# A change to a kernel

A Trainium2 kernel in Tile. Each change is traced through the code before it is run; then its result is given, and at the end why.

## The inputs

From the reference program:

~~~python
D_MODEL = 1024
BATCH = 1
SEQ = 1024
DEPTH = 1
N_NSA_HEADS = 8
NSA_KV_GROUPS = 2
NSA_HEAD_DIM = 64
CMP_LEN = 32
CMP_STRIDE = 16
CMP_HIDDEN = 256
SLC_BLOCK = 64
SLC_TOP_N = 16
WINDOW = 512
N_MLA_HEADS = 8
MLA_NOPE_DIM = 64
MLA_ROPE_DIM = 32
MLA_V_DIM = 64
MLA_Q_LORA = 256
MLA_KV_LORA = 128
ROPE_THETA = 10000.0
MIX_WIDTH = N_NSA_HEADS * NSA_HEAD_DIM + N_MLA_HEADS * MLA_V_DIM
D_FF = -(-8 * D_MODEL // (3 * 256)) * 256
D_PLE = 256
QBLK = 128
ALPHA = (2 * DEPTH) ** 0.25
BETA = (8 * DEPTH) ** -0.25
LN_EPS = 1e-5
RMS_EPS = 1e-6
NEG_INF = -1e30
FORCE_SCORE = 1e6
NSA_KV_W = NSA_KV_GROUPS * NSA_HEAD_DIM
IN_SPLITS = (N_NSA_HEADS * NSA_HEAD_DIM, NSA_KV_W, NSA_KV_W, NSA_KV_W, NSA_KV_W, NSA_KV_W, NSA_KV_W,
             3 * N_NSA_HEADS, MLA_Q_LORA, MLA_KV_LORA, MLA_ROPE_DIM)
D_IN = sum(IN_SPLITS)
kernel_name = 'hybrid_nsa_mla_deepnorm_block'
_first_inputs = setup_inputs
_narrow_inputs = setup_inputs
~~~

The reference program's inputs, by name, type and shape:

~~~text
x: float32 [1, 1024, 1024]
p: float32 [1, 1, 1024, 256]
w_in: float32 [1, 1024, 1720]
w_ck1: float32 [1, 2048, 256]
w_ck2: float32 [1, 256, 64]
pos_ck: float32 [1, 32, 64]
w_cv1: float32 [1, 2048, 256]
w_cv2: float32 [1, 256, 64]
pos_cv: float32 [1, 32, 64]
mla_q_norm: float32 [1, 256]
w_uq: float32 [1, 256, 768]
mla_kv_norm: float32 [1, 128]
w_ukv: float32 [1, 128, 1024]
w_out: float32 [1, 1024, 1024]
ln1_g: float32 [1, 1024]
ln1_b: float32 [1, 1024]
w_up: float32 [1, 1024, 5632]
w_down: float32 [1, 2816, 1024]
ln2_g: float32 [1, 1024]
ln2_b: float32 [1, 1024]
w_ple_gate: float32 [1, 1024, 1024]
w_ple: float32 [1, 256, 1024]
ln3_g: float32 [1, 1024]
ln3_b: float32 [1, 1024]
~~~

## The kernel

This version passes the check below. Parts that the changes do not touch are left out, as marked.

~~~python
import math
import numpy as np
import concourse.bass as bass
import concourse.tile as tile
from concourse import mybir
F32 = mybir.dt.float32
F32R = mybir.dt.float32r
AF = mybir.ActivationFunctionType
OP = mybir.AluOpType
PSUM = bass.MemoryType.PSUM
T = 1024
D = 1024
KT = D // 128
NB = T // 128
DH = 64
NCMP = 63
CSTEP = 16
HID = 256
WIN = 512
FF = 2816
NF = FF // 128
QL = 256
HM = 8
QKD = 96
ALPHA = 2.0 ** 0.25
LN_EPS = 1e-5
RMS_EPS = 1e-6
BIG = 1e33
LOWEST = 1e30
GELU_C = math.sqrt(2.0 / math.pi)
SLOTS = 43
HALVES = 12
DPAIRS = 11
SKEW = 6
PVLAG = 2
CDMA = 1
LATK = (1, 1)
LATQ = (2, 5)
LATV = ((-4, 18), (-1, 20), (-1, 20), (2, 22), (4, 24), (5, 26), (7, 27), (9, 28))
BATCH = ((0, 1), (1, 2), (2, 3), (3, 4))
LATW = (53, 64, 64, 104)
LATA = (67, 4, 1, 3, 4, 7)
LATZ = (109, 113, 117, 118, 121, 122, 125)
QORD = (tuple(range(8)), tuple(range(8))[::-1])
CORD = 12
CAHEAD = 2
OUTW = (3, 7, 9, 11, 13)
OUTD = 1
OUTE = ("pp", "ad", "ap", "pp", "ap", "pp", "pp", "pp")
LAG = 2
SLOT = T
def f(ap):
    return ap.bitcast(F32)
def build(tc, A, out, dbg=None, stop=None):
    with tc.tile_pool(name="sb", bufs=1) as sb, tc.tile_pool(name="dr", bufs=1, space=bass.MemoryType.DRAM) as dr:
        with tc.manual_schedule():
            body(tc, sb, dr, A, out, dbg, stop)
def body(tc, sb, dr, A, out, dbg, stop):
    nc = tc.nc
    pe, act, dve, pool = nc.tensor, nc.scalar, nc.vector, nc.gpsimd
    def dump(name, ap):
        if dbg is not None and name in dbg:
            nc.sync.dma_start(dbg[name], f(ap) if ap.dtype == F32R else ap)
    def slot(dt=F32, n=SLOT):
        return sb.tile([128, SLOT], dt, name="b", tag="b", bufs=SLOTS)[:, :n]
    def kslot(n, dt=F32R):
        return sb.tile([128, 64 + T], dt, name="kk", tag="kk", bufs=4)[:, :n]
    def hslot(dt=F32, n=512):
        return sb.tile([128, 512], dt, name="h", tag="h", bufs=HALVES)[:, :n]
    def small(shape, tag, bufs, dt=F32):
        return sb.tile(shape, dt, name=tag, tag=tag, bufs=bufs)
    psum = {}
    def banks_of(n):
        if psum:
            psum["pool"].release()
            psum.clear()
        if n:
            psum["pool"] = tc.alloc_tile_pool(name="ps", bufs=1, space=PSUM, reuse_waits="tile")
            psum["n"] = n
    def bank():
        return psum["pool"].tile([128, 512], F32, name="p", tag="p", bufs=psum["n"])
    banks_of(8)
    def hi(h, x, eng):
        if eng == "a":
            act.activation(h, x, AF.Copy)
        else:
            pool.tensor_scalar(h, x, 1.0, 1.0, op0=OP.mult, op1=OP.mult)
    def lo(h, l, x, eng):
        if eng == "d":
            dve.tensor_sub(l, x, f(h))
        else:
            pool.tensor_tensor(l, x, f(h), op=OP.subtract)
    def hi_lo(h, l, x, eng="ad"):
        hi(h, x, eng[0])
        lo(h, l, x, eng[1])
    def mm3(ps, ah, al, bh, bl, start, stop, more=False):
        pe.matmul(ps, ah, bh, start=start, stop=False, skip_group_check=more)
        pe.matmul(ps, ah, bl, start=False, stop=False, skip_group_check=more)
        pe.matmul(ps, al, bh, start=False, stop=stop, skip_group_check=more)
    def load_small(name, shape):
        t = sb.tile(shape, F32, name=name)
        nc.sync.dma_start(t, A[name])
        return t
# ... lines 104 to 110 left out
    def proj_item(ct):
        items.append((("T", ct), A["wT"][ct].rearrange("p k n -> p (k n)"), 1024, "pd"))
# ... lines 113 to 137 left out
    at = {"dma": 0, "split": 0, "limit": where[("uq", 0)]}
    def room(dt=F32, n=512):
        return hslot(dt, n) if n <= 512 else slot(dt, n)
    def fetch(to):
        while at["dma"] < min(to, at["limit"]):
            key, src, n, eng = items[at["dma"]]
            raw[key] = room(n=n)
            step = n if key[0] != "x" else 512
            for c in range(0, n, step):
                nc.sync.dma_start(raw[key][:, c:c + step], src[:, c:c + step])
            at["dma"] += 1
    def split(to):
        fetch(to)
        while at["split"] < min(to, at["limit"]):
            key, src, n, eng = items[at["split"]]
            r = raw.pop(key)
            h, l = room(F32R, n), room(F32R, n)
            step = n if key[0] != "x" else 512
            for c in range(0, n, step):
                hi_lo(h[:, c:c + step], l[:, c:c + step], r[:, c:c + step], eng)
            parts[key] = (h, l)
            at["split"] += 1
    def split_apart(key):
        def first():
            k, src, n, eng = items[at["split"]]
            assert k == key
            at["limit"] = max(at["limit"], at["split"] + 1)
            fetch(at["split"] + 1)
            parts[key] = room(F32R, n), room(F32R, n)
            hi(parts[key][0], raw[key], eng[0])
            at["split"] += 1
        def second():
            h, l = parts[key]
            lo(h, l, raw.pop(key), items[where[key]][3][1])
        return first, second
    def get(key, ahead=1, dma=3):
        i = where[key] + 1
        split(i + ahead)
        fetch(i + dma)
        return parts.pop(key)
# ... lines 178 to 187 left out
    ident = sb.tile([128, 128], F32, name="ident")
    half = sb.tile([128, 1], F32, name="half")
    gate = sb.tile([128, NB, 24], F32, name="gate")
    kpe = sb.tile([128, NB, 32], F32, name="kpe")
    rstd = sb.tile([128, 2, NB, 2], F32, name="rstd")
    dve.memset(half, -0.5)
    X = {}
# ... lines 195 to 210 left out
    def evac_b(tb, ps):
        t = lat[tb // 2][:, tb % 2, :]
        if tb % 2:
            act.activation(t, ps[:, :384], AF.Copy)
        else:
            dve.tensor_copy(t, ps[:, :384])
    natural("B", 384, evac_b, True)
    nc.sync.dma_start(ident, A["ident"])
    cs = load_small("cs", [128, NB, 64])
    def rms():
        for tb in range(NB):
            sq = hslot(n=QL)
            t = lat[tb // 2][:, tb % 2, :]
            act.activation(sq, t[:, :QL], AF.Square, scale=1.0 / 16.0, accum_out=rstd[:, 0, tb, 0:1])
            act.activation(sq[:, :128], t[:, QL:], AF.Square, accum_out=rstd[:, 0, tb, 1:2])
        dve.tensor_scalar(rstd[:, 0, :, 0], rstd[:, 0, :, 0], 1.0, RMS_EPS, op0=OP.mult, op1=OP.add)
        dve.tensor_scalar(rstd[:, 0, :, 1], rstd[:, 0, :, 1], 1.0 / 128, RMS_EPS, op0=OP.mult, op1=OP.add)
        pool.tensor_tensor(rstd[:, 1, :, :], rstd[:, 0, :, :],
                           half.rearrange("p (a b) -> p a b", a=1).to_broadcast([128, NB, 2]), op=OP.pow)
    VV = [[slot(F32R, T).rearrange("p (t b a d) -> p t b a d", t=4, b=2, a=2) for _ in range(2)] for g in range(2)]
    kg = hslot().rearrange("p (t n) -> p t n", t=NB)
    def evac_a(tb, ps):
        v = ps[:, :256].rearrange("p (b g d) -> p b g d", b=2, g=2)
        V = [VV[g][tb // 4][:, tb % 4] for g in range(2)]
        for g in range(2):
            act.activation(V[g][:, :, 0, :], v[:, :, g, :], AF.Copy)
        act.activation(kg[:, tb, :56], ps[:, 256:312], AF.Copy)
        for g in range(2):
            dve.tensor_sub(V[g][:, :, 1, :], v[:, :, g, :], f(V[g][:, :, 0, :]))
    rms()
    natural("A", 312, evac_a, False)
    def gates_rope():
        act.activation(gate, kg[:, :, 32:56], AF.Exp, scale=-1.0)
        t = hslot().rearrange("p (a t d) -> p a t d", a=2, t=NB)
        dve.tensor_mul(t[:, 0, :, :], kg[:, :, :32], cs[:, :, :32])
        dve.tensor_mul(t[:, 1, :, :16], kg[:, :, 16:32], cs[:, :, 32:48])
        dve.tensor_mul(t[:, 1, :, 16:], kg[:, :, :16], cs[:, :, 48:])
        dve.tensor_add(kpe, t[:, 0, :, :], t[:, 1, :, :])
        dve.tensor_scalar(gate, gate, 1.0, None, op0=OP.add)
        dve.reciprocal(gate, gate)
    gates_rope()
    QS = [None] * 8
    KS = [[None, None], [None, None]]
    KW = [[None, None], [None, None]]
    KC2 = [None, None]
    def evac_q(ct, t0, ps):
        ts = slice(t0, t0 + ps.shape[1])
        rows = [(slice(64 * o, 64 * o + 64), slice(64 - 64 * o, 128 - 64 * o)) for o in (0, 1)]
        sc = [-0.125 * 2.0 ** (2 * ct + o + 1) for o in (0, 1)]
        if t0 == 0:
            QS[2 * ct:2 * ct + 2] = [slot(F32R, T), slot(F32R, T)]
        Q = QS[2 * ct:2 * ct + 2]
        for q, (r, r2), s in zip(Q, rows, sc):
            act.activation(q[r, ts], ps[r, :], AF.Copy, scale=s)
        for q, (r, r2), s in zip(Q, rows, sc):
            dve.scalar_tensor_tensor(q[r2, ts], ps[r, :], s, f(q[r, ts]), op0=OP.mult, op1=OP.subtract)
    def evac_k(K, off):
        def go(ct, t0, ps):
            ts = slice(off + t0, off + t0 + 512)
            if t0 == 0:
                for g in (0, 1):
                    K[g] = [kslot(off + T) if off else slot(F32R, T) for _ in range(2)]
            rows = [(slice(64 * g, 64 * g + 64), slice(64 - 64 * g, 128 - 64 * g)) for g in (0, 1)]
            for i in (0, 1):
                for (h, l), r in zip(K, rows):
                    act.activation(h[r[i], ts], ps[r[0], :], AF.Copy)
            for i in (0, 1):
                for (h, l), r in zip(K, rows):
                    dve.tensor_sub(l[r[i], ts], ps[r[0], :], f(h[r[0], ts]))
        return go
    def evac_c(i):
        def go(ct, t0, ps):
            if t0 == 0:
                KC2[i] = slot(n=T).rearrange("p (g u) -> p g u", g=2)
            us = slice(t0 // 2, t0 // 2 + 256)
            for g in (0, 1):
                src = ps[64 * g:64 * g + 64, :].rearrange("p (u two) -> p two u", two=2)
                for par in (0, 1):
                    dst = KC2[i][64 * par:64 * par + 64, g, us]
                    if par:
                        dve.tensor_copy(dst, src[:, par, :])
                    else:
                        act.activation(dst, src[:, par, :], AF.Copy)
        return go
    def proj_t(ct, evac, between=None, n=512):
        wh, wl = get(("T", ct), 0)
# ... lines 297 to 309 left out
    VC = sb.tile([128, 2, 2, DH], F32R, name="VC")
    blks = {}
    def comp_blk(i, j0):
        js = slice(j0, j0 + 4)
        blk, bh, bl = hslot(n=4 * N2), hslot(F32R, 4 * N2), hslot(F32R, 4 * N2)
        b4 = blk.rearrange("p (j g c) -> p j g c", j=4, g=2)
        for g in range(2):
# ... lines 317 to 319 left out
            dve.tensor_tensor(b4[:, :, g, :], src,
                              cpos[i][:, js].rearrange("p (j o) -> p j o", o=1).to_broadcast([128, 4, NCMP]),
                              op=OP.add)
        hi_lo(bh, bl, blk, "ad")
        blks[i, j0] = bh, bl
    phs = [None, None]
    csteps = [(i, j0) for i in range(2) for j0 in range(0, CSTEP, 4)]
    def comp_prep(n):
        if n < len(csteps):
            i, j0 = csteps[n]
            comp_blk(i, j0)
            split(where["kv"[i], j0] + 1)
    def comp_mm(i):
        def go(q):
            if q == 0:
                phs[i] = bank()
            j0 = 4 * q
            wh, wl = get(("kv"[i], j0), 0, CDMA)
            bh, bl = blks.pop((i, j0))
            for j in range(4):
                bs = slice(j * N2, j * N2 + N2)
                ws = slice(j * HID, j * HID + HID)
                mm3(phs[i][:N2, :HID], bh[:, bs], bl[:, bs], wh[:, ws], wl[:, ws],
                    j0 + j == 0, j0 + j == CSTEP - 1)
            comp_prep(4 * i + q + CAHEAD)
        return go
    def comp_act(ph):
        u = slot(n=4 * HID).rearrange("p (a n) -> p a n", a=4)[:N2]
        p = ph[:N2, :HID]
        act.activation(u[:, 0, :], p, AF.Square)
        dve.tensor_scalar(u[:, 1, :], u[:, 0, :], 0.044715 * GELU_C, GELU_C, op0=OP.mult, op1=OP.add)
        dve.tensor_mul(u[:, 2, :], p, u[:, 1, :])
        act.activation(u[:, 3, :], u[:, 2, :], AF.Tanh)
        dve.tensor_scalar(u[:, 3, :], u[:, 3, :], 0.5, 0.5, op0=OP.mult, op1=OP.add)
        dve.tensor_mul(u[:, 0, :], u[:, 3, :], p)
        return u[:, 0, :]
    def comp_tr(u):
        hh, hl = hslot(F32R, 256), hslot(F32R, 256)
        pt = bank()
        for m in range(2):
            pe.transpose(pt[:, m * 128:m * 128 + N2], u[:, m * 128:m * 128 + 128], ident[:N2, :N2])
        src = pt[:, :256].rearrange("p (m c) -> p m c", m=2)[:, :, :N2].rearrange("p m (g c) -> p m g c", g=2)
        for z in (hh, hl):
            dve.memset(f(z).rearrange("p (n c) -> p n c", c=64)[:, :, 63:], 0.0)
        h4, l4 = [z.rearrange("p (m g c) -> p m g c", m=2, g=2) for z in (hh, hl)]
        for m in range(2):
            act.activation(h4[:, m, :, :NCMP], src[:, m], AF.Copy)
            dve.tensor_sub(l4[:, m, :, :NCMP], src[:, m], f(h4[:, m, :, :NCMP]))
        return hh, hl
    def ahead(key):
        return lambda q: split(where[key] + 1) if q == 0 else None
# ... lines 371 to 383 left out
    for g in range(2):
        act.activation(KS[g][0][:, :64], pk[:, g * 64:g * 64 + 64], AF.Copy)
        dve.tensor_sub(KS[g][1][:, :64], pk[:, g * 64:g * 64 + 64], f(KS[g][0][:, :64]))
    (hh, hl), (w2h, w2l) = hv, (w2h[:, 256:], w2l[:, 256:])
# ... lines 388 to 393 left out
    for g in range(2):
        src = pv[:64, g * 64:g * 64 + 64]
        for r in (slice(0, 64), slice(64, 128)):
            act.activation(VC[r, g, 0, :], src, AF.Copy)
            dve.tensor_sub(VC[r, g, 1, :], src, f(VC[:64, g, 0, :]))
    proj_t(2, evac_q, ahead(("T", 3)))
# ... lines 400 to 407 left out
    MX = {}
    def mix_tile(part, tb):
        if (part, tb // 2) not in MX:
            MX[part, tb // 2] = slot(n=T).rearrange("p (t k q) -> p t k q", t=2, k=4)
        return MX[part, tb // 2][:, tb % 2]
    def fused(W, ps, bias, scale, m):
        dve.tensor_tensor_reduce(out=W, in0=ps, in1=bias, op0=OP.add, op1=OP.min, scale=scale, scalar=LOWEST,
                                 accum_out=m)
    def qk_mm(ps, terms, c0, c1):
        for i, (q, k) in enumerate(terms):
            pe.matmul(ps, q, k[:, c0:c1], start=i == 0, stop=i == len(terms) - 1)
    def scores(W, n, terms, head, bias, scale, st, hbias=None, WH=None):
        S = psum["pool"].tile([128, 2, 512], F32, name="s", tag="s", bufs=2)
# ... lines 421 to 430 left out
                qk_mm(S[:, 0, :off + w], terms, 0, head + w)
            else:
                qk_mm(S[:, c, off:off + w], terms, head + c * w, head + c * w + w)
        if head:
            fused(WH, ph, hbias, scale, st[:, 0:1])
        m = st[:, 1:2] if head else st[:, 0:1]
        if nch == 1:
            fused(W[:, :n], S[:, 0, off:off + w], bias, scale, m)
        else:
            fused(W[:, :n].rearrange("p (c w) -> p c w", c=2), S[:, :, off:off + w],
                  bias.rearrange("p (c w) -> p c w", c=2), scale, m)
    class Unit:
        def __init__(self, n, head, gates, guard, qk):
            self.n, self.head, self.gates, self.guard, self._qk = n, head, gates, guard, qk
            self.k = 2 if head else 1
        def qk(self, G, i):
            k = self.k
            if G.st is None:
                G.st = small([128, 24], "st", 4)
            self.low, self.sum, self.inv = [G.st[:, (4 * z + i) * k:(4 * z + i + 1) * k] for z in range(3)]
            self.W = slot(n=self.n)
            self.WH = small([128, 64], "wh", 12) if self.head else None
            self.rows = [self.WH, self.W] if self.head else [self.W]
            self._qk(self)
        def ex(self):
            for m, w in enumerate(self.rows):
                act.activation(w, w, AF.Exp, bias=self.low[:, m:m + 1], scale=-1.0,
                               accum_out=self.sum[:, m:m + 1])
        def scale(self):
            for m, w in enumerate(self.rows):
                pool.tensor_scalar(w, w, self.inv[:, m:m + 1],
                                   self.gates[m], op0=OP.mult, op1=OP.mult)
    def nsa_unit(g, hh, qb, br):
        h = 4 * g + hh
        slope = 2.0 ** -(h + 1)
        k0 = max(0, qb - 4)
        n = 128 * (qb + 1) if br == 0 else 128 * (qb + 1 - k0)
        gt = gate[:, qb, 3 * h:3 * h + 3]
        def qk(u):
            q = QS[h][:, qb * 128:qb * 128 + 128]
            if br == 0:
                scores(u.W, n, [(q, KS[g][0]), (q, KS[g][1])], 64, Ds[:, T - n:], slope, u.low,
                       Dc[:, 56 - 8 * qb:120 - 8 * qb], u.WH)
            else:
                scores(u.W, n, [(q, KW[g][0][:, k0 * 128:]), (q, KW[g][1][:, k0 * 128:])], 0,
                       Dw[:, WIN + 128 - n:], slope, u.low)
        if br == 0:
            return Unit(n, True, [gt[:, 0:1], gt[:, 1:2]], qb == 0, qk)
        return Unit(n, False, [gt[:, 2:3]], False, qk)
    class Chain:
        def __init__(self, steps, fin):
            self.left, self.fin, self.bank = steps, fin, None
    class Group:
        def __init__(self, units, steps, chain):
            self.units, self.steps, self.chain, self.st = units, steps, chain, None
        def sm(self, i):
            for i0, i1 in BATCH:
                if i1 == i + 1:
                    us = self.units[i0:i1]
                    k = us[0].k
                    s, r = self.st[:, (4 + i0) * k:(4 + i1) * k], self.st[:, (8 + i0) * k:(8 + i1) * k]
                    if us[0].guard:
                        g = s.rearrange("p (u k) -> p u k", k=k)[:, :, 0:1]
                        dve.tensor_scalar(g, g, 1e-30, None, op0=OP.max)
                    dve.reciprocal(r, s)
                    for u in us:
                        u.scale()
    held = []
    def tr(G, s):
        col, rows, u0, v = G.steps[s]
        pt = bank()
        th = hslot(F32R)
        tl = hslot(F32R) if rows == 128 else None
        for i in range(u0, 4):
            u = G.units[i]
            pe.transpose(pt[:rows, i * 128:i * 128 + 128], u.WH if col < 0 else u.W[:, col:col + rows], ident)
        c = slice(u0 * 128, 512)
        if rows == 128:
            th, tl = th[:, c], tl[:, c]
            hi_lo(th, tl, pt[:, c])
        else:
            hi_lo(th[:64, c], th[64:, c], pt[:64, c])
            th = th[:, c]
        held.append((G.chain, v, c, th, tl))
        if s == len(G.steps) - 1:
            for u in G.units:
                u.W = u.WH = u.rows = None
    def pvm():
        ch, v, c, th, tl = held.pop(0)
        start = ch.bank is None
        if start:
            ch.bank = bank()
        ch.left -= 1
        v = v()
        pe.matmul(ch.bank[:, c], v, th, start=start, stop=tl is None and ch.left == 0)
        if tl is not None:
            pe.matmul(ch.bank[:, c], v, tl, start=False, stop=ch.left == 0)
        if ch.left == 0:
            ch.fin(ch.bank)
    def slices(G, nsl):
        n = len(G.steps)
        def sl(a, b):
            def go():
                for s in range(a, b):
                    tr(G, s)
                    while len(held) > PVLAG:
                        pvm()
            return go
        cut = [round(i * n / nsl) for i in range(nsl + 1)]
        return [sl(a, b) for a, b in zip(cut[:-1], cut[1:])]
    def fold(ps):
        t = hslot()[:64, :]
        act.activation(t, ps[64:128, :], AF.Copy)
        return t
    def nsa_fin(g, qb):
        def go(ps):
            t = fold(ps)
            pv4 = ps[:64, :].rearrange("p (a b q) -> p b a q", a=2, b=2)
            t4 = t.rearrange("p (a b q) -> p b a q", a=2, b=2)
            M = mix_tile(0, qb)
            for o in range(2):
                dve.tensor_add(M[64 * o:64 * o + 64, 2 * g:2 * g + 2, :], pv4[:, o], t4[:, o])
        return go
    def mla_fin(h, q0):
        def go(ps):
            t = fold(ps)
            r = slice(64 * (h % 2), 64 * (h % 2) + 64)
            for i in range(0, 4, 2):
                mix_tile(1, q0 + i)
                c = slice(i * 128, i * 128 + 256)
                dve.tensor_add(MX[1, (q0 + i) // 2][r, :, h // 2, :],
                               ps[:64, c].rearrange("p (t q) -> p t q", t=2),
                               t[:, c].rearrange("p (t q) -> p t q", t=2))
        return go
    M = {}
    SC = QKD ** -0.5
    def lat_fetch(key):
        def go():
            at["limit"] = where[key] + 1
            fetch(at["limit"])
        return go
    def lat_weights():
        M["wuq"] = [get(("uq", k), 0, 0) for k in range(2)]
        M["gq"] = load_small("gq", [128, 2])
        M["gkv"] = load_small("gkv", [128, 1])
        M["cT"] = (slot(F32R, T), slot(F32R, T))
    def lat_a(tb):
        def go():
            t = lat[tb // 2][:, tb % 2, :]
            pool.tensor_scalar(t[:, :QL], t[:, :QL], rstd[:, 1, tb, 0:1], 1.0, op0=OP.mult, op1=OP.mult)
            pool.tensor_scalar(t[:, QL:], t[:, QL:], rstd[:, 1, tb, 1:2], 1.0, op0=OP.mult, op1=OP.mult)
        return go
    def lat_b(tb):
        def go():
            t = lat[tb // 2][:, tb % 2, :]
            ts = slice(tb * 128, tb * 128 + 128)
            pt = bank()
            for k in range(3):
                pe.transpose(pt[:, k * 128:k * 128 + 128], t[:, k * 128:k * 128 + 128], ident)
            qh, ql = [hslot(F32R, 256).rearrange("p (k n) -> p k n", k=2) for _ in range(2)]
            ch, cl = M["cT"]
            work = ((qh[:, 0, :], ql[:, 0, :], pt[:, :128], M["gq"][:, 0:1]),
                    (qh[:, 1, :], ql[:, 1, :], pt[:, 128:256], M["gq"][:, 1:2]),
                    (ch[:, ts], cl[:, ts], pt[:, 256:384], M["gkv"][:, 0:1]))
            for h, l, p, g in work:
                act.activation(h, p, AF.Copy, scale=g)
            for h, l, p, g in work:
                dve.scalar_tensor_tensor(l, p, g, f(h), op0=OP.mult, op1=OP.subtract)
            M["qc", tb] = qh, ql
        return go
    def rope(o, a, b):
        dve.tensor_mul(o, a, b)
    def lat_c(tb, i):
        def go():
            qh, ql = M["qc", tb]
            c4 = cs[:, tb, :].rearrange("p (o d) -> p o d", o=1)
            if tb % 2 == 0:
                M["qn", i, tb // 2] = slot(n=768).rearrange("p (t h d) -> p t h d", t=2, h=4)
            qn = M["qn", i, tb // 2][:, tb % 2]
            pq = bank()
            for k in range(2):
                wh, wl = M["wuq"][k]
                c = slice(i * 384, i * 384 + 384)
                mm3(pq[:, :384], qh[:, k, :], ql[:, k, :], wh[:, c], wl[:, c], k == 0, k == 1)
            act.activation(qn.rearrange("p h d -> p (h d)"), pq[:, :384], AF.Copy, scale=-SC)
            t = hslot(n=256).rearrange("p (a h d) -> p a h d", a=2, h=4)
            rope(t[:, 0, :, :], qn[:, :, 64:], c4[:, :, :32].to_broadcast([128, 4, 32]))
            rope(t[:, 1, :, :16], qn[:, :, 80:], c4[:, :, 32:48].to_broadcast([128, 4, 16]))
            rope(t[:, 1, :, 16:], qn[:, :, 64:80], c4[:, :, 48:].to_broadcast([128, 4, 16]))
            dve.tensor_add(qn[:, :, 64:], t[:, 0, :, :], t[:, 1, :, :])
            if i:
                M.pop(("qc", tb))
        return go
    def lat_pe(hf):
        def go():
            if hf == 0:
                M["wkv"] = get(("ukv", 0), 0, 0)
                M["k"] = [(slot(F32R, T), slot(F32R, T)) for _ in range(2)]
            pt = bank()
            for i in range(4):
                pe.transpose(pt[:32, i * 128:i * 128 + 128], kpe[:, 4 * hf + i, :], ident)
            ts = slice(hf * 512, hf * 512 + 512)
            (h0, l0), (h1, l1) = M["k"]
            for h in (h0, h1):
                act.activation(h[64:96, ts], pt[:32, :], AF.Copy)
            for l in (l0, l1):
                dve.tensor_sub(l[64:96, ts], pt[:32, :], f(h0[64:96, ts]))
        return go
    def lat_tri():
        M["tri"] = slot(n=T)
        nc.sync.dma_start(M["tri"], A["tri"])
    def lat_v(b, tb):
        def go():
            if tb % 2 == 0:
                M["v", b, tb // 2] = slot(F32R, T).rearrange("p (t h a d) -> p t h a d", t=2, h=4, a=2)
            V = M["v", b, tb // 2]
            ts = slice(tb * 128, tb * 128 + 128)
            c = slice(512 + b * 256, 768 + b * 256)
            (wh, wl), (ch, cl) = M["wkv"], M["cT"]
            p = bank()
            mm3(p[:, :256], ch[:, ts], cl[:, ts], wh[:, c], wl[:, c], True, True)
            p4 = p[:, :256].rearrange("p (h d) -> p h d", h=4)
            act.activation(V[:, tb % 2, :, 0, :], p4, AF.Copy)
            dve.tensor_sub(V[:, tb % 2, :, 1, :], p4, f(V[:, tb % 2, :, 0, :]))
        return go
    def lat_k(h, hf):
        def go():
            (wh, wl), (ch, cl) = M["wkv"], M["cT"]
            c = slice(h * 64, h * 64 + 64)
            kh, kl = M["k"][h % 2]
            ts = slice(hf * 512, hf * 512 + 512)
            p = bank()
            mm3(p[:64, :], wh[:, c], wl[:, c], ch[:, ts], cl[:, ts], True, True)
            act.activation(kh[:64, ts], p[:64, :], AF.Copy)
            dve.tensor_sub(kl[:64, ts], p[:64, :], f(kh[:64, ts]))
        return go
    def lat_q(h, hf):
        def go():
            if hf == 0:
                M["q", h] = (slot(F32R, T), slot(F32R, T))
            qh, ql = M["q", h]
            p = bank()
            for i in range(4):
                tb = 4 * hf + i
                pe.transpose(p[:QKD, i * 128:i * 128 + 128],
                             M["qn", h // 4, tb // 2][:, tb % 2, h % 4, :], ident)
            ts = slice(hf * 512, hf * 512 + 512)
            act.activation(qh[:QKD, ts], p[:QKD, :], AF.Copy)
            dve.tensor_sub(ql[:QKD, ts], p[:QKD, :], f(qh[:QKD, ts]))
        return go
    def mla_unit(h, qb):
        n = 128 * (qb + 1)
        def qk(u):
            (qh, ql), (kh, kl) = M["q", h], M["k"][h % 2]
            qs = slice(qb * 128, qb * 128 + 128)
            terms = [(qh[:QKD, qs], kh[:QKD, :]), (ql[:QKD, qs], kh[:QKD, :]), (qh[:QKD, qs], kl[:QKD, :])]
            scores(u.W, n, terms, 0, M["tri"][:, T - n:], 1.0, u.low)
        return Unit(n, False, [1.0], False, qk)
    def pipeline(groups, hooks):
        pend = []
        t = 0
        prev = None
        for gi, G in enumerate(groups):
            for i, u in enumerate(G.units):
                u.qk(G, i)
                if prev is not None:
                    prev[0].sm(prev[1])
                for hk in hooks.get((gi, i), []):
                    hk()
                while pend and pend[0][0] <= t:
                    pend.pop(0)[1]()
                u.ex()
                prev = G, i
                t += 1
            for k, s in enumerate(slices(G, 4)):
                pend.append((t + LAG + k, s))
        prev[0].sm(prev[1])
        while pend:
            pend.pop(0)[1]()
        while held:
            pvm()
    groups = []
    for g in range(2):
        for qb in QORD[g]:
            k0 = max(0, qb - 4)
            chain = Chain(2 * qb + 3 - k0, nsa_fin(g, qb))
            for br in range(2):
                units = [nsa_unit(g, hh, qb, br) for hh in range(4)]
                def val(br, g, kb):
                    return lambda: VV[g][kb // 4][:, kb % 4, br, :, :].rearrange("p a d -> p (a d)")
                if br == 0:
                    steps = [(128 * kb, 128, 0, val(0, g, kb)) for kb in range(qb + 1)]
                    steps.append((-1, 64, 0, lambda g=g: VC[:, g, :, :].rearrange("p a d -> p (a d)")))
                    groups.append(Group(units, steps, chain))
                else:
                    steps = [(128 * (kb - k0), 128, 0, val(1, g, kb)) for kb in range(k0, qb + 1)]
                    groups.append(Group(units, steps, chain))
    hooks = {}
    def hook(gi, i, fn):
        hooks.setdefault((gi, i), []).append(fn)
    def lv(h, kb):
        return lambda: M["v", h // 4, kb // 2][:, kb % 2, h % 4, :, :].rearrange("p a d -> p (a d)")
    NG = len(groups)
    def at_unit(n, fn):
        hook(n // 4, n % 4, fn)
    at_unit(LATW[0], lat_fetch(("uq", 1)))
    for key, n in zip((("uq", 0), ("uq", 1), ("ukv", 0)), LATW[1:4]):
        for k, fn in enumerate(split_apart(key)):
            at_unit(n + k, fn)
    at_unit(LATA[0], lat_weights)
    for tb in range(NB):
        n, a, b, c, d = [LATA[0] + round(tb * LATA[1])] + list(LATA[2:])
        at_unit(n + a, lat_a(tb))
        at_unit(n + b, lat_b(tb))
        at_unit(n + c, lat_c(tb, 0))
        at_unit(n + d, lat_c(tb, 1))
    at_unit(LATW[3] - 5, lat_fetch(("ukv", 0)))
    for n, fn in zip(LATZ, (lat_pe(0), lat_pe(1), lat_k(0, 0), lat_k(0, 1), lat_q(0, 0), lat_q(0, 1), lat_tri)):
        at_unit(n, fn)
    for tb in range(NB):
        for b, n in enumerate(LATV[tb]):
            hook(NG + n // 4, n % 4, lat_v(b, tb))
    for h in range(HM):
        if h:
            for hf in range(2):
                hook(NG + 2 * h - 2 + LATK[hf] // 4, LATK[hf] % 4, lat_k(h, hf))
                hook(NG + 2 * h - 2 + LATQ[hf] // 4, LATQ[hf] % 4, lat_q(h, hf))
        for q0 in ((0, 4) if h + 1 < HM else (4, 0)):
            steps = [(kb * 128, 128, max(0, kb - q0), lv(h, kb)) for kb in range(q0 + 4)]
            groups.append(Group([mla_unit(h, q0 + i) for i in range(4)], steps, Chain(q0 + 4, mla_fin(h, q0))))
    hook(NG + 2 * HM - 4, 0, lat_fetch(("out", 0)))
    for k, n in enumerate(OUTW):
        a, b = split_apart(("out", k))
        for z, m in ((a, n), (b, n + OUTD)):
            hook(NG + 2 * HM - 4 + m // 4, m % 4, z)
        if k + 1 < len(OUTW):
            hook(NG + 2 * HM - 4 + n // 4, n % 4, lat_fetch(("out", k + 1)))
    if stop == 1:
        groups = groups[:NG]
    pipeline(groups, hooks)
    M.clear()
    banks_of(8)
    if stop == 1 or stop == 2:
        for part in range(stop):
            for tb in range(NB):
                dump(f"MX{part}{tb}", mix_tile(part, tb))
        banks_of(0)
        return
    class Stats:
        def __init__(self, x):
            self.x, self.s, self.n = x, small([128, 24], "ls", 4), 0
        def add(self, c0, c1):
            self.n += 6
            dve.bn_stats(self.s[:, self.n:self.n + 6], self.x[:, c0:c1])
        def done(self):
            s = self.s
            dve.bn_aggr(s[:, 0:2], s[:, 6:6 + self.n])
            dve.tensor_scalar(s[:, 2:3], s[:, 1:2], LN_EPS, None, op0=OP.add)
            pool.tensor_tensor(s[:, 3:4], s[:, 2:3], half, op=OP.pow)
            return s[:, 0:1], s[:, 3:4], s[:, 4:5]
    def norm_a(x, st=None):
        if st is None:
            st = Stats(x)
            for c in (0, 512):
                st.add(c, c + 512)
        mean, rs, nm = st.done()
        pool.tensor_scalar(nm, mean, -1.0, rs, op0=OP.mult, op1=OP.mult)
        act.activation(x, x, AF.Identity, scale=rs, bias=nm)
    def norm_b(x, gb, eng="p"):
        dve.tensor_mul(x, x, gb[0])
        if eng == "p":
            pool.tensor_tensor(x, x, gb[1], op=OP.add)
        else:
            dve.tensor_add(x, x, gb[1])
    def load_ln(i):
        r = []
        for n in (f"ln{i}_g", f"ln{i}_b"):
            t = slot(n=D)
            a = A[n]
            nc.sync.dma_start(t, bass.AP(tensor=a.tensor, offset=a.offset, ap=[[0, 128], [1, D]]))
            r.append(t)
        return r
    tail = where["p", 0]
    at["limit"] = tail
    ln = load_ln(1)
    WO = [get(("out", k), 0, 2) for k in range(KT)]
    acc = [None] * NB
    XR, MH = {}, {}
    x1d = [dr.tile([128, D], F32, name=f"x1d{tb}") for tb in range(NB)]
    def out_load(tb):
        XR[tb] = slot(n=D)
        nc.sync.dma_start(XR[tb], A["x"][tb * 128:tb * 128 + 128, :])
    def out_split(tb):
        mh, ml = slot(F32R, T), slot(F32R, T)
        for part in range(2):
            c = slice(part * 512, part * 512 + 512)
            hi_lo(mh[:, c], ml[:, c], mix_tile(part, tb).rearrange("p k q -> p (k q)"))
        MH[tb] = mh, ml
    def out_proj(tb):
        mh, ml = MH.pop(tb)
        xr = XR.pop(tb)
        acc[tb] = slot(n=D)
        halves = [slice(c, c + 512) for c in (0, 512)]
        ps = [bank(), bank()]
        todo = [(k, c) for c in range(2) for k in range(KT)]
        if tb == NB - 1:
            todo.sort()
        for k, c in todo:
            ks = slice(k * 128, k * 128 + 128)
            mm3(ps[c], mh[:, ks], ml[:, ks], WO[k][0][:, halves[c]], WO[k][1][:, halves[c]], k == 0, k == KT - 1)
        st = Stats(acc[tb])
        for c in range(2):
            a = acc[tb][:, halves[c]]
            dve.scalar_tensor_tensor(a, xr[:, halves[c]], ALPHA, ps[c], op0=OP.mult, op1=OP.add)
            st.add(c * 512, c * 512 + 512)
        mean, rs, nm = st.done()
        pool.tensor_scalar(nm, mean, -1.0, rs, op0=OP.mult, op1=OP.mult)
        return rs, nm
    XQ = {}
    BF = [[None, None], [None, None]]
    TX = {}
    def tr_x1(tb):
        hf, q = tb // 4, tb % 4
        two = None if hf == 0 else kslot(T, F32)
        for b in range(2):
            p = bank()
            for i in range(4):
                k = 4 * b + i
                pe.transpose(p[:, i * 128:i * 128 + 128], acc[tb][:, k * 128:k * 128 + 128], ident)
            if hf == 0:
                if q % 2 == 0:
                    BF[b][q // 2] = slot(n=T)
                d = BF[b][q // 2][:, q % 2 * 512:q % 2 * 512 + 512]
            else:
                d = two[:, b * 512:b * 512 + 512]
            act.activation(d, p, AF.Copy)
            TX[tb, "22" if hf and b else ("11", "21")[b] if hf == 0 else "12"] = d
    def t_sums(tb):
        b11, b21, b12, b22 = TX[tb - 4, "11"], TX[tb - 4, "21"], TX.pop((tb, "12")), TX[tb, "22"]
        t2 = hslot()
        dve.tensor_sub(b11, b12, b11)
        dve.tensor_sub(t2, b22, b11)
        TX.update({(tb, "t1"): b11, (tb, "t2"): t2, (tb, "t3"): b12, (tb, "t4"): b21})
        if tb < NB - 2:
            t_more(tb, pool)
    def t_more(tb, eng):
        b12, b21, b22, t2 = [TX[tb, nm] for nm in ("t3", "t4", "22", "t2")]
        eng.tensor_tensor(b12, b22, b12, op=OP.subtract)
        eng.tensor_tensor(b21, b21, t2, op=OP.subtract)
    def put(tb, nm):
        q = tb % 4
        if nm not in XQ:
            XQ[nm] = [[slot(F32R, T).rearrange("p (k t) -> p k t", k=2) for _ in range(2)] for _ in range(2)]
        x3 = TX[tb, nm].rearrange("p (k t) -> p k t", k=4)
        dst = [[a[:, :, q * 128:q * 128 + 128] for a in XQ[nm][kp]] for kp in range(2)]
        for kp in range(2):
            act.activation(dst[kp][0], x3[:, 2 * kp:2 * kp + 2, :], AF.Copy)
        for kp in range(2):
            dve.tensor_sub(dst[kp][1], x3[:, 2 * kp:2 * kp + 2, :], f(dst[kp][0]))
    RAW, SS, WP7 = {}, {}, {}
    def g_fetch(i):
        RAW["g", i] = slot(n=D)
        nc.sync.dma_start(RAW["g", i], A["wup"][i, :, 0, :])
    def u_fetch(i):
        if i < NF:
            RAW[i] = [slot(n=D), slot(n=D)]
            for j in range(2):
                (act if 0 < i < 3 else nc.sync).dma_start(RAW[i][j], A["wup"][i, :, j, :])
    def u_sum(i, part):
        if i >= NF:
            return
        g, u = RAW[i]
        a11, a21, a22 = g[:, :512], u[:, :512], u[:, 512:]
        t = SS[i, part] = slot(n=T)
        if part == 0:
            pool.tensor_tensor(t[:, :512], a21, a22, op=OP.add)
            pool.tensor_tensor(t[:, 512:], t[:, :512], a11, op=OP.subtract)
        else:
            pool.tensor_tensor(t[:, :512], a11, a21, op=OP.subtract)
            pool.tensor_tensor(t[:, 512:], g[:, 512:], SS[i, 0][:, 512:], op=OP.subtract)
    def u_split(i, what):
        if i >= NF:
            return
        if what == "u":
            t = slot(F32R, T)
            h, l = t[:, :512], t[:, 512:]
            hi_lo(h, l, RAW[i][1][:, 512:])
# ... lines 918 to 921 left out
        ps = {"g": (1, 2), "s12": (5, 6), "s34": (7, 3)}[what]
# ... lines 923 to 926 left out
    XOF = {1: "11", 2: "21", 3: "22", 4: "t4", 5: "t1", 6: "t2", 7: "t3"}
    BK = {}
    hd = [[dr.tile([128, 512], F32, name=f"hd{m}_{n}") for n in range(1, 8)] for m in range(DPAIRS)]
    td = [[dr.tile([128, 512], F32, name=f"td{m}_{n}") for n in range(1, 5)] for m in range(DPAIRS)]
    CO, HA = {}, {}
    def u_prod(i, n):
        key = (i, {1: "x", 6: "x", 5: "x", 3: "x", 2: "y", 7: "z", 4: "z"}[n])
        first = n in (1, 2, 7)
        if first:
            BK[key] = bank()
        ps = BK[key]
        wh, wl = WP7.pop((i, n))
        for k in range(4):
            xh, xl = [a[:, k % 2, :] for a in XQ[XOF[n]][k // 2]]
            c = slice(k * 128, k * 128 + 128)
            mm3(ps, wh[:, c], wl[:, c], xh, xl, first and k == 0, k == 3, not first)
    def u_evac(i, n):
        if n in (1, 6, 5):
            t = CO[i, n] = hslot()
            act.activation(t, BK[i, "x"], AF.Copy)
            if n == 5:
                dve.tensor_add(t, t, BK[i, "z"])
# ... lines 949 to 953 left out
        elif n == 3:
            t = hslot()
            act.activation(t, BK.pop((i, "x")), AF.Silu)
            h = CO.pop((i, 5))
# ... lines 958 to 964 left out
    def keep_h(i, hf, h):
        HA[i, hf] = h
        n = {(0, 0): 1, (1, 0): 2, (1, 1): 4}.get((i % 2, hf))
        if n:
            nc.sync.dma_start(hd[i // 2][n - 1], h)
    def hpair(m):
        if m == DPAIRS - 1:
            return hslot(), hslot()
        s = kslot(T, F32)
        return s[:, :512], s[:, 512:]
    def h_sums(m):
        a11, a21, a12, a22 = HA.pop((2 * m, 0)), HA.pop((2 * m, 1)), HA.pop((2 * m + 1, 0)), HA.pop((2 * m + 1, 1))
        s1, s2 = hpair(m)
        pool.tensor_tensor(s1, a21, a22, op=OP.add)
        nc.sync.dma_start(hd[m][4], s1)
        pool.tensor_tensor(s2, s1, a11, op=OP.subtract)
        nc.sync.dma_start(hd[m][5], s2)
        pool.tensor_tensor(a11, a11, a21, op=OP.subtract)
        nc.sync.dma_start(hd[m][6], a11)
        pool.tensor_tensor(a12, a12, s2, op=OP.subtract)
        nc.sync.dma_start(hd[m][2], a12)
    WD = {}
    def d_fetch(m):
        if m < DPAIRS:
            WD[m] = [slot(n=D), slot(n=D)]
            for j in range(2):
                nc.sync.dma_start(WD[m][j], A["wdown"][2 * m + j])
# ... lines 992 to 1015 left out
    def at_pos(k, fn, *args):
        todo.setdefault(max(k, -1), []).append((fn, args))
# ... lines 1018 to 1041 left out
        for tb in tbs:
            at_pos(k, put, tb, nm)
    def jobs(k):
        for fn, args in todo.pop(k, []):
            fn(*args)
    def x1_done(tb):
        norm_b(acc[tb], ln, "d")
        nc.sync.dma_start(x1d[tb], acc[tb])
# ... lines 1050 to 1052 left out
    for tb in range(NB):
# ... lines 1054 to 1070 left out
        if tb == NB - 1:
            t_sums(tb - 1)
            u_split(1, "g")
        act.activation(acc[tb], acc[tb], AF.Identity, scale=nrm[0], bias=nrm[1])
        if 1 <= tb <= 4:
            put(tb - 1, "11")
# ... lines 1077 to 1079 left out
    WO = None
# ... lines 1081 to 1083 left out
    for tb in (4, 5, 6):
# ... lines 1085 to 1087 left out
        for tb in range(NB):
# ... lines 1089 to 1091 left out
    ORDER = (1, 2, 6, 5, 3, 7, 4)
    units = [(n, m) for n in ORDER for m in range(DPAIRS)]
    RW, UN = {}, {}
    DEEP = 30
    def d_load(k):
        if k < len(units):
            n, m = units[k]
            t = RW[k] = slot(n=T) if k % 2 and k < DEEP else kslot(T, F32)
            nc.sync.dma_start(t[:, :512], hd[m][n - 1])
            if n in (1, 2, 3):
                src = A["wdown"][2 * m + (n > 1)][:, (n == 3) * 512:(n == 3) * 512 + 512]
            else:
                src = td[m][{5: 0, 6: 1, 7: 2, 4: 3}[n]]
            nc.sync.dma_start(t[:, 512:], src)
    def d_split(k):
        if k < len(units):
            h, l = slot(F32R, T), slot(F32R, T)
            hi_lo(h, l, RW.pop(k))
            UN[k] = h, l
# ... lines 1111 to 1138 left out
    def ln2_row(tb):
        norm_a(acc[tb])
    X2 = {}
    def tr_x2(tb):
        h, l = slot(F32R, T), slot(F32R, T)
        for b in range(2):
            p = bank()
            for i in range(4):
                k = 4 * b + i
                pe.transpose(p[:, i * 128:i * 128 + 128], acc[tb][:, k * 128:k * 128 + 128], ident)
            c = slice(b * 512, b * 512 + 512)
            act.activation(h[:, c], p, AF.Copy)
            dve.tensor_sub(l[:, c], p, f(h[:, c]))
        X2[tb] = (h, l)
# ... lines 1153 to 1157 left out
    NR = {}
    def ln2_step(tb, what):
        if what == 0:
            st = Stats(acc[tb])
            for c in (0, 512):
                st.add(c, c + 512)
            mean, rs, nm = st.done()
            pool.tensor_scalar(nm, mean, -1.0, rs, op0=OP.mult, op1=OP.mult)
            NR[tb] = rs, nm
        elif what == 1:
            act.activation(acc[tb], acc[tb], AF.Identity, scale=NR[tb][0], bias=NR[tb][1])
        else:
            norm_b(acc[tb], ln2, "d")
    for tb in range(4):
        for what, d in ((0, 0), (1, 2), (2, 3)):
            more.setdefault(base + 5 * tb + d, []).append((ln2_step, tb, what))
    XB, YB = {}, {}
    XAT = (2, 4, 6, 8, 13, 15, 17, 19)
    for k, (n, m) in enumerate(units):
        if m == 0:
            if n in (1, 2, 7):
                B = [bank() for _ in range(4)]
                if n == 1:
                    XB = B
                else:
                    YB = B
            B = YB if n in (2, 7, 4) else XB
# ... lines 1185 to 1198 left out
        if m == DPAIRS - 1:
            lft, rgt = slice(0, 512), slice(512, D)
            for b in range(4):
                x, y = acc[b], acc[4 + b]
                if n in (1, 6, 5, 3):
                    o = {1: x[:, lft], 6: y[:, lft], 5: y[:, rgt], 3: x[:, rgt]}[n]
                    dve.scalar_tensor_tensor(o, o, ALPHA, B[b], op0=OP.mult, op1=OP.add)
                elif n != 7:
                    o = {2: x[:, lft], 4: y[:, lft]}[n]
# ... lines 1208 to 1211 left out
            if n == 3:
                XB = None
    YB = B = None
    assert not more, more
    E = {}
    def embed(tb):
        ts = slice(tb * 128, tb * 128 + 128)
        for c in range(2):
            cs_ = slice(c * 512, c * 512 + 512)
            e = E[tb, c] = bank()
            for k in range(2):
                mm3(e, PT[k][0][:, ts], PT[k][1][:, ts], WP[k][0][:, cs_], WP[k][1][:, cs_], k == 0, k == 1)
    def gated(tb):
# ... lines 1225 to 1227 left out
        for c0, c1 in ((0, 512), (512, D)) if tb + 1 < NB else ((0, 512), (512, 768), (768, D)):
            g = bank()[:, :c1 - c0]
            for k in range(KT):
                ks = slice(k * 128, k * 128 + 128)
                mm3(g, xh[:, ks], xl[:, ks], WG[k][0][:, c0:c1], WG[k][1][:, c0:c1], k == 0, k == KT - 1)
            m = hslot(n=c1 - c0)
            act.activation(m, g, AF.Sigmoid)
            dve.tensor_mul(m, m, E[tb, c0 // 512][:, c0 % 512:c0 % 512 + c1 - c0])
            dve.scalar_tensor_tensor(x[:, c0:c1], x[:, c0:c1], ALPHA, m, op0=OP.mult, op1=OP.add)
            st.add(c0, c1)
        E.pop((tb, 0)), E.pop((tb, 1))
        if tb + 1 < NB:
# ... lines 1240 to 1243 left out
        for c in halves:
            dve.scalar_tensor_tensor(x[:, c], x[:, c], mean, ln3[0][:, c], op0=OP.subtract, op1=OP.mult)
        for c in halves:
            dve.scalar_tensor_tensor(x[:, c], x[:, c], rs, ln3[1][:, c], op0=OP.mult, op1=OP.add)
            nc.sync.dma_start(out[tb * 128:tb * 128 + 128, c], x[:, c])
    def store(tb):
        norm_b(acc[tb], ln3, "d" if tb == NB - 2 else "p")
        nc.sync.dma_start(out[tb * 128:tb * 128 + 128, :], acc[tb])
    tr_x2(0)
    tr_x2(1)
    PT, WP = [None] * 2, [None] * 2
# ... lines 1255 to 1258 left out
    WG = [get(("gate", k), 0, 0) for k in range(KT)]
    norm_a(acc[4])
    norm_b(acc[4], ln2)
    for tb in range(NB):
# ... lines 1263 to 1273 left out
def consts():
    o = {"ident": np.eye(128, dtype=np.float32)}
    inv = (np.float32(10000.0) ** (-np.arange(16, dtype=np.float32) / np.float32(16))).astype(np.float32)
    ang = (np.arange(T, dtype=np.float32)[:, None] * inv[None, :]).astype(np.float64)
    co, si = np.cos(ang).astype(np.float32), np.sin(ang).astype(np.float32)
    cs = np.concatenate([co, co, -si, si], -1)
    o["cs"] = np.ascontiguousarray(cs.reshape(NB, 128, 64).transpose(1, 0, 2))
    i = np.arange(128)[:, None]
    d = i + 896 - np.arange(T)[None, :]
# ... lines 1283 to 1290 left out
def layouts(I):
# ... lines 1292 to 1307 left out
    o["wc2"] = c(np.concatenate([a, a, b, b], -1).reshape(128, 2, 2, 2, DH).transpose(0, 2, 1, 3, 4).reshape(128, 512))
    o["wuq"] = c(I["w_uq"][0].reshape(2, 128, HM * QKD).transpose(1, 0, 2))
    a = I["w_ukv"][0].reshape(128, HM, 2, 64)
    o["wukv"] = c(a.transpose(0, 2, 1, 3).reshape(128, 1024))
    o["gq"] = c(I["mla_q_norm"][0].reshape(2, 128).T)
# ... lines 1313 to 1324 left out
def kernel(**inputs):
    import concourse.bacc as bacc
    from concourse.bass_utils import run_bass_kernel_spmd
    arrays = layouts({k: np.asarray(v) for k, v in inputs.items()})
    nc = bacc.Bacc("TRN2", target_bir_lowering=False, num_devices=1, dynamic_dma_scratch_size=1024)
    A = {n: nc.dram_tensor("in_" + n, a.shape, mybir.dt.from_np(a.dtype), kind="ExternalInput").ap()
         for n, a in arrays.items()}
    out = nc.dram_tensor("out", (T, D), F32, kind="ExternalOutput").ap()
    with tile.TileContext(nc) as tc:
        build(tc, A, out)
    r = run_bass_kernel_spmd(nc, [{"in_" + n: a for n, a in arrays.items()}], core_ids=[0])
    return r.results[0]["out"].reshape(1, T, D)
~~~

## The check

Each version is built for the chip and then run in the instruction-level simulator with its race detector on. The run must end, and the outputs must be finite and agree with the reference within bounds. A version can fail by a data race, a semaphore race, a deadlock, NaN or inf, wrong values, a read of memory that it has not written, or a refusal by the build. The simulator fills memory that was never written with NaN and refuses most reads of bytes that still belong to an earlier tile. Tile gives a tile its slot at its first write; tiles of one tag take their slots in the order in which the code first writes them, while other ready work may be reordered; a deadlock over slots is found when the kernel is built.

## Change 1, to the kernel above

~~~diff
--- before.py
+++ after.py
@@ -598,28 +598,31 @@
                 dve.scalar_tensor_tensor(l, p, g, f(h), op0=OP.mult, op1=OP.subtract)
             M["qc", tb] = qh, ql
         return go
-    def rope(o, a, b):
-        dve.tensor_mul(o, a, b)
     def lat_c(tb, i):
         def go():
             qh, ql = M["qc", tb]
-            c4 = cs[:, tb, :].rearrange("p (o d) -> p o d", o=1)
-            if tb % 2 == 0:
-                M["qn", i, tb // 2] = slot(n=768).rearrange("p (t h d) -> p t h d", t=2, h=4)
-            qn = M["qn", i, tb // 2][:, tb % 2]
+            if i == 0:
+                M["qn", tb] = slot(n=HM * QKD).rearrange("p (h d) -> p h d", h=HM)
+            qn = M["qn", tb]
             pq = bank()
             for k in range(2):
                 wh, wl = M["wuq"][k]
                 c = slice(i * 384, i * 384 + 384)
                 mm3(pq[:, :384], qh[:, k, :], ql[:, k, :], wh[:, c], wl[:, c], k == 0, k == 1)
-            act.activation(qn.rearrange("p h d -> p (h d)"), pq[:, :384], AF.Copy, scale=-SC)
-            t = hslot(n=256).rearrange("p (a h d) -> p a h d", a=2, h=4)
-            rope(t[:, 0, :, :], qn[:, :, 64:], c4[:, :, :32].to_broadcast([128, 4, 32]))
-            rope(t[:, 1, :, :16], qn[:, :, 80:], c4[:, :, 32:48].to_broadcast([128, 4, 16]))
-            rope(t[:, 1, :, 16:], qn[:, :, 64:80], c4[:, :, 48:].to_broadcast([128, 4, 16]))
-            dve.tensor_add(qn[:, :, 64:], t[:, 0, :, :], t[:, 1, :, :])
+            act.activation(qn[:, 4 * i:4 * i + 4, :].rearrange("p h d -> p (h d)"), pq[:, :384], AF.Copy, scale=-SC)
             if i:
                 M.pop(("qc", tb))
+        return go
+    def lat_r(tb):
+        def go():
+            c4 = cs[:, tb, :].rearrange("p (o d) -> p o d", o=1)
+            qn = M["qn", tb]
+            t = hslot().rearrange("p (a h d) -> p a h d", a=2, h=HM)
+            for o, a, b, n in ((t[:, 0, :, :], qn[:, :, 64:], c4[:, :, :32], 32),
+                               (t[:, 1, :, :16], qn[:, :, 80:], c4[:, :, 32:48], 16),
+                               (t[:, 1, :, 16:], qn[:, :, 64:80], c4[:, :, 48:], 16)):
+                dve.tensor_tensor(o, a, b.to_broadcast([128, HM, n]), op=OP.mult)
+            dve.tensor_tensor(qn[:, :, 64:], t[:, 0, :, :], t[:, 1, :, :], op=OP.add)
         return go
     def lat_pe(hf):
         def go():
@@ -673,7 +676,7 @@
             for i in range(4):
                 tb = 4 * hf + i
                 pe.transpose(p[:QKD, i * 128:i * 128 + 128],
-                             M["qn", h // 4, tb // 2][:, tb % 2, h % 4, :], ident)
+                             M["qn", tb][:, h, :], ident)
             ts = slice(hf * 512, hf * 512 + 512)
             act.activation(qh[:QKD, ts], p[:QKD, :], AF.Copy)
             dve.tensor_sub(ql[:QKD, ts], p[:QKD, :], f(qh[:QKD, ts]))
@@ -744,6 +747,7 @@
         at_unit(n + b, lat_b(tb))
         at_unit(n + c, lat_c(tb, 0))
         at_unit(n + d, lat_c(tb, 1))
+        at_unit(n + d + 1, lat_r(tb))
     at_unit(LATW[3] - 5, lat_fetch(("ukv", 0)))
     for n, fn in zip(LATZ, (lat_pe(0), lat_pe(1), lat_k(0, 0), lat_k(0, 1), lat_q(0, 0), lat_q(0, 1), lat_tri)):
         at_unit(n, fn)
~~~

### Trace

1. Hunks in order.
 - `rope` is removed. `lat_c` now writes a per-block tile `M["qn", tb]` (tag "b", 8 heads × 96 = 768 columns) instead of `M["qn", i, tb // 2]` (two blocks × 4 heads × 96 = 768).
 - New `lat_r(tb)` does the rotation over 8 heads with one `hslot()` of 512 columns (tag "h").
 - `lat_q` transposes `M["qn", tb][:, h, :]`.
 - `at_unit(n + d + 1, lat_r(tb))` adds one hook per block.
 - No bank, semaphore or SBUF total is declared anew; `SLOTS = 43` stays.

2. Are the new shapes right? `t` is 2 × 8 × 32 = 512, which is `hslot()`. `c4` is [128, 1, 64], and its slices of 32, 16 and 16 broadcast to [128, 8, n]. The output halves match. The scale write `qn[:, 4 * i:4 * i + 4, :]` covers 384 contiguous columns, equal to `pq[:, :384]`. All operands of the vector ops lie in SBUF in fp32 and start at partition 0, so the Trainium skill's quadrant hazard for two SBUF inputs does not arise. Closed.

3. Does every read follow its write? With LATA = (67, 4, 1, 3, 4, 7), block tb has n = 67 + 4tb. `lat_c(tb, 0)` is at n + 4, `lat_c(tb, 1)` at n + 7 and `lat_r` at n + 8. Block 0: 71, 74, 75. Block 3: 83, 86, 87. Block 7: 99, 102, 103. The first `lat_q(0, 0)` is at 121. Both halves of the heads are written before `lat_r` reads them, and the rotation is finished before the transposes. The in-place add writes columns 64 to 95 after the three products have read them, and Tile tracks these accesses. Closed.

4. Slots during NSA. Old: block 0 took two tiles (i = 0, 1), block 1 none, eight by block 6. New: one per block, eight by block 7. The new count is never above the old at a block's end, so this phase does not get tighter.

5. When do those eight slots become free? Old: tiles with i = 0 serve heads 0 to 3, so their last readers are `lat_q(3, 0)` and `lat_q(3, 1)`. Four slots return there. New: every tile holds all eight heads, so the last readers are `lat_q(7, 0)` and `lat_q(7, 1)`. Four slots more stay occupied from head 3's transposes to head 7's. Is there room for them in 43?

6. Ticks of the MLA phase are counted from its first unit; group j covers ticks 4j to 4j + 3. `lat_q(h, hf)` is hooked at group 2h − 2 + LATQ[hf] // 4, unit LATQ[hf] % 4, with LATQ = (2, 5). Head 3: ticks 18 and 21. Head 4: 26 and 29. Head 7: 50 and 53. So the four extra slots are held from 21 onward.

7. Live `W` tiles at tick 27. Slices run at group end + 2, 3, 4, 5, after that tick's `qk`. Group 4 (q0 = 0, ticks 16 to 19) has its last slice at tick 25, so it is gone. Group 5 (q0 = 4, ticks 20 to 23) has 8 steps, two per slice, at 26, 27, 28 and 29. Unit 0's last step is kb = 4, in the slice at 28, so all four of its W tiles are live. Group 6 (ticks 24 to 27) adds three before tick 27 and the fourth at tick 27. That is 7 held, and the eighth requested.

8. Other tag "b" tiles that still have a later access at tick 27:
 - `MX`: part 0 four, read in the output projection; part 1 four, written first in head 0 and filled by every later head. Total 8.
 - `M["v", 0, *]`: four, read by the transposed-product matmuls of head 3 (group 7, slices from tick 34). `M["v", 1, *]`: first written for tb = 0, 2, 4, 6 at ticks 18, 20, 24, 27, the last one in the hook after the `qk` of tick 27. So 3 are live. Total 7.
 - `M["k"]`: two pairs, 4. `M["cT"]`: 2, read by `lat_k` until head 7.
 - `M["wkv"]`: the "ukv" parts; `lat_k` slices columns up to 512 and `lat_v` up to 1024, so both parts exceed 512 columns and `room` takes slots: 2.
 - `M["q", 3]`: 2, read until tick 31. `M["q", 4]`: 2, written at tick 26.
 - `M["tri"]`: 1.
 - `M["qn", tb]`: 8 in the new version, 4 in the old.

9. Sum in the new version: 8 + 7 + 4 + 2 + 2 + 4 + 1 + 8 = 36, plus 7 W tiles = 43. All slots are taken, and the W of tick 27 needs a 44th. In the old version the same point holds 39 and the request makes 40. One tick later the old version has v = 8 and 9 W tiles: 32 + 1 + 9 = 42, which fits 43 and agrees with the constant of the passing code.

10. Could a slot free itself before that write? The W is first written by `fused` on the vector engine in unit 27. Its predecessors in code order release nothing more: the slice at tick 26 covers steps 0 and 1 of group 5, and units 0 to 3 are read again in steps 2 to 7; `lat_v` at 26 reads `wkv` and `cT`, which are needed later. The next releases come from group 5's slices at tick 28, and those run after the `qk`, exponent and vector work of unit 27. Also tick 27 itself asks for the last `M["v", 1, 3]`, and tick 28 for another W, which would make 46.

11. Can reordering relieve it? Tiles of the tag are first written in code order, so the `fused` writes into the W tiles of later units cannot precede this W. `tc.manual_schedule()` keeps each engine's instructions in the order written; the write that waits for a slot stands ahead of the `lo` subtractions of the later slices, and those slices contain the last reads of group 5's W tiles. The wait is for reads that come later in the code, and likely depends on work behind itself. Left-out lines (`scores`, partly) could only add live tiles of this tag, not free any of those listed.

12. The remaining place, tag "h": `lat_r` takes one 512-column tile per block in place of two 256-column ones, read out at once within the hook. It makes no new long hold.

13. Finding: shapes, order and operands are sound, but regrouping the tiles by block instead of by head half ends the early release of four slots. In head 3 the slots run out with every holder's last reader later in the code. Forecast: a deadlock over tag "b" slots, found when the kernel is built.

Verdict before the run: it deadlocks (chance of passing: 8 in 100).

### Result

The version deadlocked.

~~~text
DeadlockException: Deadlock detected!
Tile b_5924 (needed by I-5929, InstCustomDveAnt from kernel.py::414) is waiting for a slot of tag 'b' (without tag= or offset=, a tile's tag is its name) of pool 'sb' (bufs=43); all of that tag's slots are held by b_1804, b_2115, b_2528, b_3022, b_3202, b_3203, b_3330, b_3509, b_3657, b_3825, b_3973, b_4130, b_4278, b_4424, b_4563, b_4564, b_4687, b_4688, b_4689, b_4690, b_5036, b_5061, b_5085, b_5194, b_5272, b_5390, b_5392, b_5543, b_5545, b_5605, b_5612, b_5613, b_5681, b_5698, b_5727, b_5763, b_5792, b_5819, b_5827, b_5845, b_5874, b_5888, b_5889.
Tile p_5975 (needed by I-5976, InstMatmult from kernel.py::97) is waiting for a slot of tag 'p' (without tag= or offset=, a tile's tag is its name) of pool 'ps' (bufs=4); all of that tag's slots are held by p_5933, p_5939, p_5948, p_5951.
If the tiles on a line above must be live at the same time, raise bufs= for their tag or give some of them another tag.
  line 1337, in kernel: with tile.TileContext(nc) as tc:
~~~

## Trying a fix

Steps 5 and 9 found it: `b_5924`, needed by I-5929 (line 414, `fused`), is a W tile facing 43 held `b` slots; the eight block-wise `M["qn", tb]` outlive head 3. A repair must supply four slots; tag `kk` has four idle once `KS` is read out.

~~~diff
--- before.py
+++ after.py
@@ -574,5 +574,5 @@
         M["gq"] = load_small("gq", [128, 2])
         M["gkv"] = load_small("gkv", [128, 1])
-        M["cT"] = (slot(F32R, T), slot(F32R, T))
+        M["cT"] = (kslot(T), kslot(T))
     def lat_a(tb):
         def go():
@@ -641,10 +641,11 @@
         return go
     def lat_tri():
-        M["tri"] = slot(n=T)
+        M["tri"] = kslot(T, F32)
         nc.sync.dma_start(M["tri"], A["tri"])
     def lat_v(b, tb):
         def go():
             if tb % 2 == 0:
-                M["v", b, tb // 2] = slot(F32R, T).rearrange("p (t h a d) -> p t h a d", t=2, h=4, a=2)
+                s = kslot(T) if (b, tb) == (1, 0) else slot(F32R, T)
+                M["v", b, tb // 2] = s.rearrange("p (t h a d) -> p t h a d", t=2, h=4, a=2)
             V = M["v", b, tb // 2]
             ts = slice(tb * 128, tb * 128 + 128)
~~~

Four long-lived tiles leave tag `b`, cancelling the four extra `qn` slots. `KS[0]` is last read at unit 59, before `cT` at 68; `KS[1]` at unit 123, before `tri` at 125 and the value tile at tick 18. After tick 49 `cT` no longer offsets the extra tiles, leaving two more than before until tick 50, where the count stays below 43. Left-out `kk` uses are the remaining risk; likely those tiles are `KS` alone. Chance of passing: 87 in 100.

The patched version passed the check.

The pass confirms that four `b` slots were enough for the check; the patched version was not run on a chip. "A repair must supply four slots" is too strict: step 9 puts the old version at 42 of 43, so four extra tiles make 46, and by that count three slots would do. It cures the fault and keeps the eight-head rotation. "before `cT` at 68" is false: `LATA` puts `lat_b(0)` at unit 70. That `kk` holds only `KS` earlier was a guess at left-out lines. Given up: `tri`'s load may wait for a `KS[1]` slot. None of the three moves was tested alone.

## Why change 1 failed

The rule, from the given check and the message: a tag's tiles are first written in code order, and a slot returns only after the old tile's last access. Before the change, the four `i = 0` tiles had their last reads in head 3's transposes, at ticks 18 and 21, ahead of the fullest point; the block-wise tiles are read until ticks 50 and 53, after it. The bank shortage on the message's second line is likely a consequence.

On a chip. The build stops while the instructions are being ordered, so no program exists and nothing reaches a chip.

The trace in hindsight. The forecast was right. Step 5 decided it, by asking when the eight slots are given back; steps 7 to 9 turned that into a count. The recount gives the same ticks: 18 and 21 for head 3, 26 and 29 for head 4, and 26 to 29 for group 5's slices. The message's names do not identify the tiles, so the exact tick remains likely. Step 8 took the width of `M["wkv"]` from the printed slices of `lat_k` and `lat_v`, and the printed `wukv` layout with its 1024 columns agrees; step 11 allowed for the left-out part of `scores`. The bank shortage was not foreseen. The patched version passed with `SLOTS` at 43 and the block-wise tiles kept, which fits a shortage of slots and no fault in the rotation.

To carry over. When a change regroups data in slot tiles of a shared tag, compare the last reader of each tile as well as the number of tiles, and count the live tiles at the fullest later point.
